# A change to a kernel

A Trainium2 kernel in raw Bass. Each change is traced through the code before it is run; then its result is given, and at the end why.

## The inputs

From the reference program:

~~~python
D_MODEL = 1024
BATCH = 1
SEQ = 256
DEPTH = 2
GRID_W = 64
CTX_LEN = 256
N_EVEN = (DEPTH + 1) // 2
N_ODD = DEPTH // 2
MIX_WIDTH = D_MODEL
DA_HEADS = 4
DA_DK = 64
DA_DV = 2 * DA_DK
MLA_HEADS = 4
MLA_NOPE = 128
MLA_ROPE = 64
MLA_V = 128
MLA_Q_LORA = 256
MLA_KV_LORA = 128
EV_IN = 3 * DA_HEADS * 2 * DA_DK + MLA_Q_LORA + MLA_KV_LORA + MLA_ROPE
NA_HEADS = 16
NA_DH = 64
NA_KH = 8
NA_KW = 16
D_FF = -(-8 * D_MODEL // (3 * 256)) * 256
ROPE_THETA = 10000.0
Q_BLOCK = 128
EPS = 1e-6
NEG_INF = -1e30
CHUNK = 64
PE_DIM = 256
M_HEADS = 4
M_DK = 256
M_DV = 256
M_QK = M_HEADS * M_DK
M_V = M_HEADS * M_DV
CONV_K = 4
R_HEADS = 4
R_DK = 256
R_DV = 512
R_QK = R_HEADS * R_DK
R_V = R_HEADS * R_DV
ROPE_BASE = 10000.0
D_FF_2 = 4 * D_MODEL
IN_SIZES = (M_QK, M_QK, M_V, M_V, M_HEADS, M_HEADS, R_QK, R_QK, R_V, R_V, D_MODEL, D_MODEL)
N_IN = M_QK * 2 + M_V * 2 + M_HEADS * 2 + R_QK * 2 + R_V * 2 + D_MODEL * 2
F_GATE_OFFSET = M_QK * 2 + M_V * 2 + M_HEADS
def setup_inputs(seed=0):
    out = dict(first_inputs(seed))
    for name, value in second_inputs(seed + 1).items():
        if name != "x":
            out[name + "_2"] = value
    return out
def setup_inputs(seed=0):
    import zlib
    import numpy as np
    out = dict(_drawn_inputs(seed))
    spreads = {}
    factors = {'da_q_g': 5.784,
     'da_k_g': 5.042,
     'da_lq1': 200.0,
     'da_lk1': 3.212,
     'da_lq2': 3.305,
     'mla_q_a_g': 8.0,
     'mla_kv_a_g': 5.48,
     'mla_q_g': 8.0,
     'mla_k_g': 8.0,
     'mla_kr_g': 8.0,
     'na_q_g': 8.0,
     'na_k_g': 8.0,
     'na_rpb': 5.832,
     'conv_b_2': 8.0,
     'm_norm_g_2': 3.234,
     'r_norm_g_2': 3.182,
     'b_ff2_2': 3.392,
     'norm3_g_2': 21.02,
     'b_ff1_2': 3.148}
    for name, (base, spread) in spreads.items():
        noise = np.random.default_rng([zlib.crc32(name.encode()), seed]).standard_normal(out[name].shape)
        drawn = base * np.exp(spread * noise) if base else spread * noise
        out[name] = __import__('jax').numpy.asarray(drawn.astype(out[name].dtype))
    for name, factor in factors.items():
        out[name] = (out[name] * factor).astype(out[name].dtype)
    return out
~~~

## The kernel

This version passes the check below. Parts that the changes do not touch are left out, as marked.

~~~python
from contextlib import ExitStack
import numpy as np
import concourse.bass as bass
from concourse import mybir
ALU = mybir.AluOpType
ACT = mybir.ActivationFunctionType
F32 = mybir.dt.float32
F32R = mybir.dt.float32r
AX_X = mybir.AxisListType.X
P = 128
D = 1024
KD = D // P
# ... lines 13 to 25 left out
R_H = 4
QK_SCALE = 1.0 / 16.0
NEG = -1e30
NC_ = 512
# ... lines 30 to 40 stand in the diff
REL_W = 2 * GRID_W - 1
COLS = [("cond", 2 * KD), ("mix_g", 2 * KD), ("ffn_g", 2 * KD), ("n1", 2 * KD), ("n2", 2 * KD), ("n3", 2 * KD),
# ... lines 43 to 49 stand in the diff
    for name, n in items:
        out[name] = (at, at + n)
        at += n
    return out, at
def tables():
    s, n = spans(TABS)
    t = np.zeros((P, n), np.float32)
# ... lines 57 to 63 stand in the diff
    ang = np.stack([(tok // GRID_W).astype(np.float32)[:, None] * inv,
                    (tok % GRID_W).astype(np.float32)[:, None] * inv], 1).astype(np.float32)
    by_tile = ang.reshape(TX, P, 2, half // 2).transpose(1, 0, 2, 3)
    put("cos", np.cos(by_tile))
    put("sin", np.sin(by_tile))
    inv2 = (np.float32(10000.0) ** (-np.arange(0, 256, 2, dtype=np.float32) / np.float32(256))).astype(np.float32)
    ang2 = (inv2[:, None] * tok.astype(np.float32)[None, :]).astype(np.float32)
    put("cosT", np.cos(ang2))
    put("sinT", np.sin(ang2))
    p = np.arange(P)
    s_of = np.concatenate([np.zeros(256), np.full(128, 128)])[None, :] + p[:, None]
    t_of = np.concatenate([np.arange(256), np.arange(128, 256)])[None, :] + 0 * p[:, None]
    lg = np.log(1.0 - np.exp2(-5.0 - np.arange(R_H)))
    put("decay", np.stack([np.where(t_of >= s_of, np.exp((t_of - s_of) * g), 0.0) for g in lg], 1))
    put("mask", np.where(t_of >= s_of, 0.0, NEG))
    put("ones", np.ones((P, P)))
    put("sel_h", np.repeat(np.eye(R_H)[:, :, None], P, 2))
# ... lines 81 to 84 left out
    def now(self, *step, by=1):
        self.count += by
        self.plan[(self.name, step)] = self.count
        return self.sem, by
    def after(self, *step):
        return self.sem, self.plan.get((self.name, step), 1)
# ... lines 91 to 124 left out
def build_program(nc, plan, ins, out):
    x_d, ctx_d, chunks_d, cols_d, rows_d, tabs_d, modb_d, rel_d, brows_d, bgate_d, wgate_d, nrows_d, pT_d = ins
    ctx = ExitStack()
    with ctx:
# ... lines 129 to 134 left out
        ts, ntabs = spans(TABS)
# ... lines 136 to 146 left out
        wlo_, _ = place("w_lo", RING * CHUNK, F32R, raw_at)
        whi_, _ = place("w_hi", HI_RING * CHUNK, F32R)
        xhi_, xhi_at = place("x_hi", 4096, F32R)
        xlo_, xlo_at = place("x_lo", 4096, F32R)
        free_a, _ = place("free_a", 4096, F32, xhi_at)
        free_b, _ = place("free_b", 4096, F32, xlo_at)
# ... lines 153 to 155 left out
        xnr_, _ = place("xn_r", 4 * D, F32R, xn_at)
        G = place("G", 4096)[0]
        SCR = place("SCR", 2048)[0]
# ... lines 159 to 166 left out
        bias_ = place("bias_ring", 2 * NC_)[0]
        bias_ring = bias_[:, :].rearrange("p (b n) -> p b n", b=2)
        modc = [bias_[:, l * 96:l * 96 + 96].rearrange("p (k c) -> p k c", c=2) for l in range(2)]
        mod_bias = bias_[:, 192:288].rearrange("p (l k) -> p l k", l=2)
# ... lines 171 to 175 left out
        BIGR, _ = place("BIGR", n_big, F32R, big_at)
# ... lines 177 to 179 left out
        PS = ctx.enter_context(nc.psum_tensor("PS", [P, 8, 512], F32))
        def col(name):
            return colt[:, cs[name][0]:cs[name][1]]
        def row(name):
            return rowt[:, rs[name][0]:rs[name][1]]
        def tab(name, parts=P):
            return tabt[0:parts, ts[name][0]:ts[name][1]]
        ident = tab("ident")
        def pair_of(t, n, k):
            return tuple(a[:, 0:k * n].rearrange("p (k t) -> p k t", k=k) for a in t)
# ... lines 190 to 213 left out
        mod_row_bufs = [SCR[:, :], big(8192, 2048)]
# ... lines 215 to 221 left out
        nk_ = big(2048, 4096).rearrange("p (t c) -> p t c", t=4)
        v["nv"] = big(6144, 4096).rearrange("p (t c) -> p t c", t=4)
        v["nqT"] = big(10240, 2048).rearrange("p (h t) -> p h t", h=8)
        v["nkT"] = free_a[:, :].rearrange("p (h t) -> p h t", h=8)
# ... lines 226 to 232 stand in the diff
        rg = big(0, 4096).rearrange("p (t c) -> p t c", t=2)
        conv_ins = [big(4096 + 1040 * i, 1036).rearrange("p (s t) -> p s t", s=4) for i in range(2)]
        rqkT = big(4096, 4096).rearrange("p (c t) -> p c t", c=16)
        rv = big(8192, 4096).rearrange("p (t c) -> p t c", t=2)
# ... lines 237 to 259 left out
        projected = ev("projected")
# ... lines 261 to 264 left out
        turned = ev("turned")
        copied_v, copied_s = ev("copied_v"), ev("copied_s")
# ... lines 267 to 270 left out
        cond_ready, mod_rows, mod_turned = ev("cond_ready"), ev("mod_rows"), ev("mod_turned")
# ... lines 272 to 287 left out
        def copy_plan():
# ... lines 289 to 295 left out
            add("mlac", 3, 4, parts(cT), kind="parts")
            add("mlakr", 1, 4, lambda b: v["krT"])
# ... lines 298 to 303 left out
            for l in range(2):
                add(("ym", l), 8, 2, parts(ymT), kind="parts")
                add(("yr", l), 16, 2, parts(yrT), kind="parts")
                add(("mg", l), 8, 2, parts(hT_b), kind="parts")
            return plan_
# ... lines 309 to 318 stand in the diff
            return col(key[0])[:, key[1] * 8 + k:key[1] * 8 + k + 1]
        def hT_of(key):
            return hT_b if key[0] == "n3" else hT[2]
        def banks_of(width, j, i):
# ... lines 323 to 329 left out
        def _(pe):
            reader = {}
            state = {"c": 0, "b": 0, "m": 0, "unturned": None}
            split = []
            def claim(*banks):
                for b in banks:
                    if b in reader:
                        pe.wait_ge(*reader.pop(b))
            def take_raw(st, l):
                c = state["c"]
                state["c"] += 1
                plan.setdefault(("first chunk", st, l), c)
                pe.wait_ge(*w_in[c % RING].after(c))
                return c, ring[:, c % RING, :].rearrange("p (k n) -> p k n", k=KC)
            def take_chunk(st, l, k_tiles=KC):
                c = state["c"]
                state["c"] += 1
                plan.setdefault(("first chunk", st, l), c)
# ... lines 348 to 350 left out
                return c, tuple(a.rearrange("p (k n) -> p k n", k=k_tiles) for a in (w_hi[:, hi_slot, :], w_lo[:, c % RING, :]))
            def used(c):
                projected.alias("used", c)
            def ends(mm, c, st, l, j, g=0):
                mm.then_inc(*projected.now(st, l, j, g))
                plan[("last chunk", st, l, j)] = c
            def product(o, lhs, rhs, start, stop, group=False):
                more = dict(skip_group_check=True) if group else {}
# ... lines 359 to 361 left out
            def tokens(pair):
                return lambda kt, t: tuple(a[:, kt, t * P:(t + 1) * P] for a in pair)
            def project_tok(st, l, n, k_tiles, lhs, groups=1, freed=stored, n0=0, biased=False, need=None, between=None,
                            width=NC_, tiles_of=None):
                for j in range(n0, n0 + n):
                    if biased:
                        plan[("bias", state["c"])] = state["b"]
                        state["b"] += 1
                    for kg in range(-(-k_tiles // KC)):
                        if need and j == n0:
                            pe.wait_ge(*need(kg))
                        c, w = take_chunk(st, l)
                        by_tile = tiles_of and j == n0 and kg == 0
                        if by_tile:
                            claim(*(b for g in range(groups) for b in (2 * (g % 2), 2 * (g % 2) + 1)))
                            for kt in range(KC):
                                pe.wait_ge(*copied_v.after(tiles_of, kt))
                                for b in range(2 * groups):
                                    mm = product(PS[:, b, 0:width], lhs(kt, b), [a[:, kt, 0:width] for a in w], kt == 0, False)
                            mm.then_inc(*projected.now(("chunk", c)))
                        elif tiles_of and j == n0:
                            pe.wait_ge(*copied_v.after(tiles_of, KD - 1))
                        for g in range(0 if by_tile else groups):
                            pair = (j * groups + g) % 2
                            if kg == 0:
                                claim(2 * pair, 2 * pair + 1)
                            for t in range(2):
                                for kt in range(KC * kg, min(KC * kg + KC, k_tiles)):
                                    mm = product(PS[:, 2 * pair + t, 0:width], lhs(kt, 2 * g + t),
                                                 [a[:, kt - KC * kg, 0:width] for a in w], kt == 0, kt == k_tiles - 1)
                            if kg == (k_tiles - 1) // KC:
                                ends(mm, c, st, l, j, g)
                                reader[2 * pair] = reader[2 * pair + 1] = freed.after(st, l, j, g)
                            elif g == groups - 1:
                                mm.then_inc(*projected.now(("chunk", c)))
                        used(c)
                        if between:
                            between(kg)
            def project_feat(st, l, n, rhs, freed, width=256, k_tiles=KD, n0=0, need=None, between=None, tiles_of=None):
                per = 512 // width
                for j in range(n0, n0 + n):
                    for kg in range(-(-k_tiles // KC)):
                        if need and j == n0:
                            pe.wait_ge(*need(kg))
                        c, w = take_chunk(st, l)
                        last = kg == (k_tiles - 1) // KC
                        by_tile = tiles_of and j == n0 and kg == 0
                        if by_tile:
                            claim(*(banks_of(width, j, i)[0] for i in range(4 // per)))
                            for kt in range(KC):
                                pe.wait_ge(*copied_v.after(tiles_of, kt))
                                for s in range(4):
                                    bank, at = banks_of(width, j, s // per)[0], s % per * width
                                    mm = product(PS[:, bank, at:at + width], [a[:, kt, s * P:(s + 1) * P] for a in w],
                                                 [a[:, kt, :] for a in rhs], kt == 0 and at == 0, False, True)
                        elif tiles_of and j == n0:
                            pe.wait_ge(*copied_v.after(tiles_of, KD - 1))
                        for s in range(0 if by_tile else 4):
# ... lines 420 to 425 left out
                            if last and at + width == 512:
                                mm.then_inc(*projected.now(st, l, j, s // per))
# ... lines 428 to 430 left out
                        else:
                            mm.then_inc(*projected.now(("chunk", c)))
# ... lines 433 to 439 left out
            def sum_of_squares(key, tiles, columns=False):
# ... lines 441 to 444 left out
                if columns:
                    for t in range(2):
                        mm = pe.matmul(PS[:, b, n + t:n + t + 1], acc[:, t * P:(t + 1) * P], tab("ones")[:, 0:1],
                                       start=True, stop=True)
                mm.then_inc(*sums_bc.now(key))
                reader[b] = std_ready.after(key)
            def root_of_squares(key, tiles, bank=7):
# ... lines 452 to 454 left out
                for t in range(tiles):
                    mm = pe.matmul(PS[:, bank, t:t + 1], acc[:, t * P:(t + 1) * P], tab("ones")[:, 0:1], start=True, stop=True)
                mm.then_inc(*sums_bc.now(key))
                pe.wait_ge(*rstd_diag.after(key))
                pe.matmul(PS[:, bank, 0:n], tab("ones"), sums[tiles][2][0], start=True, stop=True).then_inc(*rstd_bc.now(key))
                reader[bank] = scaled.after(key, KD - 1)
            def after_first(key):
                todo = [key]
                def between(kg):
# ... lines 464 to 466 left out
            def turn(key, nb, tiles, src, ready=None):
                kind = copies[key][4]
                for b in range(nb):
                    bank = turn_bank(key, b)
                    claim(bank)
                    for t in range(tiles):
                        if ready and b == 0:
                            pe.wait_ge(*ready(t))
                        mm = pe.transpose(PS[:, bank, t * P:(t + 1) * P], src(b, t), ident)
                    mm.then_inc(*turned.now(key, b))
                    if kind == "plain":
                        reader[bank] = (copied_s if b % 2 else copied_v).after(key, b)
                    else:
                        reader[bank] = copied_v.after(key, b)
            def turn_halves(key, nb, src):
                for b in range(nb):
                    bank = turn_bank(key, b)
                    claim(bank)
                    for t in range(4):
                        for half in range(2):
                            mm = pe.matmul(PS[64 * half:64 * half + 64, bank, t * P:(t + 1) * P], src(b, t, half), ident,
                                           start=True, stop=True, skip_group_check=True)
                    mm.then_inc(*turned.now(key, b))
                    reader[bank] = (copied_s if b % 2 else copied_v).after(key, b)
# ... lines 491 to 494 left out
            def copied(key, n=KD):
                return lambda kg: copied_v.after(key, min(KC * kg + KC, n) - 1)
            def attend(ph):
                us = units[ph]
                probT = probsT[ph].rearrange("p (b k) -> p b k", b=2)
                def scores(u):
# ... lines 501 to 504 left out
                    for i, mats in enumerate(d["scores"]):
                        for m, (a, b) in enumerate(mats):
                            mm = pe.matmul(PS[:, s + i, 0:d["nk"]], a, b, start=m == 0, stop=m == len(mats) - 1)
                    mm.then_inc(*scored.now(ph, u))
                    for i in range(n):
                        reader[s + i] = exp_ready.after(ph, u)
                def turn_probs(u):
                    _, b, _, slot = attention_banks(ph, u)
                    pe.wait_ge(*(exp_ready if ph == "mla" else probs_ready).after(ph, u))
                    claim(b)
                    for j in range(us[u]["nk"] // P):
# ... lines 516 to 519 left out
                        else:
                            prob = mix4[:, u % 2, :] if ph == "da" else probs[ph][:, slot, 0, :]
                            mm = pe.transpose(PS[:, b, keys], prob[:, keys], ident)
                    mm.then_inc(*probs_turned.now(ph, u))
                    reader[b] = probsT_ready.after(ph, u)
                def values(u):
# ... lines 526 to 535 left out
                    reader[b] = y_out.after(ph, u)
# ... lines 537 to 541 left out
                    if u >= 1:
                        values(u - 1)
                    turn_probs(u)
                values(len(us) - 1)
# ... lines 546 to 580 stand in the diff
            def mod_row(kg):
                if kg == 1:
                    mod_chunk()
                    mod_chunk()
            def lora(st, first, k_tiles, width):
                c, w = take_chunk(st, 0, 1)
                for t in range(4):
                    pair = t % 2
                    claim(2 * pair, 2 * pair + 1)
                    for half in range(2):
                        for kt in range(k_tiles):
                            at = kt * 2 * width + half * width
                            mm = product(PS[:, 2 * pair + half, 0:width], tokens(cT)(first + kt, t),
                                         [a[:, 0, at:at + width] for a in w], kt == 0, kt == k_tiles - 1)
                    ends(mm, c, st, 0, t)
                    reader[2 * pair] = reader[2 * pair + 1] = stored_s.after(st, 0, t, 0)
                used(c)
            def even_mixer():
                def ev_in(j, tiles_of=None, between=lambda kg: mod_chunk()):
# ... lines 600 to 604 left out
                turn("mlac", 3, 4, lambda b, t: zc[:, t, b * P:(b + 1) * P])
                turn_halves("mlakr", 1, lambda b, t, half: zc[:, t, 384:448])
                ev_in(2)
                pe.wait_ge(*copied_v.after("mlac", 2))
                pe.wait_ge(*copied_s.after("mlac", 2))
# ... lines 610 to 628 left out
                await_copies("mlakr", 1)
# ... lines 630 to 632 left out
            def swiglu(l, tiles):
# ... lines 634 to 638 left out
                for part, n in enumerate(FF_PARTS[l]):
                    project_feat("ffn_in", l, n, hT[tiles], n0=n0, tiles_of=tiles_of, between=between, width=width,
                                 freed=lambda j, i: (unit_acted if i < first_u else stored).after("ffn_in", l, j, i))
                    last = part == len(FF_PARTS[l]) - 1
                    project_feat("ffn_out", l, 2, ffT[l], n0=2 * part, k_tiles=2 * n, width=width,
                                 freed=updated("ffn_out", l), between=between if l or not last else None,
                                 need=lambda kg: hidden.after("ffn", l, 2 * n0 + min(KC * kg + KC, 2 * n) - 1))
# ... lines 646 to 651 left out
            for _ in range(4):
                mod_chunk()
            root_of_squares(("mix", 0), 4, 0)
            for _ in range(4):
# ... lines 656 to 673 left out
            project_feat("w_out", 1, 2, yT_na, freed=updated("w_out", 1), need=lambda kg: y_out.after("na", 16 * kg + 15))
# ... lines 675 to 707 left out
            for l in range(2):
# ... lines 709 to 718 left out
                mm.then_inc(*projected.now("gates", l, 0, 0))
# ... lines 720 to 756 left out
                for part in range(2):
                    project_feat("ff1", l, 4, hT[2], freed=evicted("ff1", l), n0=4 * part, need=need, between=between)
                    need = between = None
                    for nb in range(2):
                        for kg in range(4):
                            if nb == 0:
                                pe.wait_ge(*hidden.after("ff1", l, 4 * part + kg, 0))
                            c, w = take_chunk("ff2", l)
                            for s in range(4):
# ... lines 766 to 772 left out
                                if part == 1 and kg == 3 and at:
                                    mm.then_inc(*projected.now("ff2", l, nb, s // 2))
# ... lines 775 to 777 left out
                            else:
                                mm.then_inc(*projected.now(("chunk", c)))
# ... lines 780 to 782 left out
                for b in range(4):
# ... lines 784 to 789 left out
                    mm.then_inc(*projected.now("w_pe", l, 0, b))
# ... lines 791 to 799 left out
        def _(sp):
            def first(st, l):
# ... lines 802 to 804 left out
            sp.dma_start(tabt[:, 0:EARLY_TABS], tabs_d[:, 0:EARLY_TABS]).then_inc(*ident_in.now(by=16))
            sp.dma_start(mod_bias, modb_d).then_inc(*modb_in.now(by=16))
            for c in range(1, n_chunks):
# ... lines 808 to 810 left out
                if c == 2 * len(MOD_PARTS[0][0]) + 3:
                    sp.dma_start(tabt[:, EARLY_TABS:], tabs_d[:, EARLY_TABS:]).then_inc(*tab_in.now(by=16))
# ... lines 813 to 815 left out
                if c >= RING:
                    sp.wait_ge(*projected.after("used", c - RING))
                if c == first("w_out", 1) + AHEAD:
                    for part in range(2):
                        if part == 0:
                            sp.wait_ge(*projected.after("od_kv", 1, 3, 1))
# ... lines 822 to 851 left out
        def _(act):
# ... lines 853 to 857 left out
            state = {"split": 0}
            def split_to(last):
                while state["split"] < min(last + 1, len(chunks)):
                    i = state["split"]
                    n = chunks[i]
                    state["split"] += 1
                    act.wait_ge(*w_in[n % RING].after(n))
                    if i >= HI_RING:
                        act.wait_ge(*projected.after("used", chunks[i - HI_RING]))
                    act.activation(w_hi[:, i % HI_RING, :], ring[:, n % RING, :], ACT.Copy).then_inc(*hi_ready.now(n))
            def split_up_to(c):
                split_to(max(i for i, n in enumerate(chunks) if n <= c))
            def split_before(st, l):
                split_up_to(plan["first chunk", st, l] + AHEAD - 1)
            def split_for(st, l, j):
                split_up_to(plan["last chunk", st, l, j] + AHEAD)
            def copy_turned(key):
                nb, tiles, width, dst, kind = copies[key]
                for b in range(nb):
                    src = PS[:, turn_bank(key, b), 0:tiles * P]
                    if kind == "plain":
                        if b % 2:
                            act.wait_ge(*turned.after(key, b))
                            act.activation(dst(b), src, ACT.Copy).then_inc(*copied_s.now(key, b))
                    elif kind == "parts":
                        act.wait_ge(*turned.after(key, b))
                        act.activation(dst(b)[0], src, ACT.Copy).then_inc(*copied_s.now(key, b))
            def square(key, tiles, k):
                acc, _, sq = sums[tiles]
# ... lines 887 to 891 left out
            def tail(key, k, write=True):
                if write:
                    act.activation(hT_of(key)[0][:, k, :], X[:, 0, k, :], ACT.Copy,
# ... lines 895 to 916 left out
            def norm_mod(key, tiles, part, middle=None):
                l, kind = key[1], 0 if key[0] == "mix" else 3
                act.wait_ge(*mods_ready.after(l, part))
                def high(k):
                    act.wait_ge(*full_ready.after(key, k))
                    act.activation(hT[tiles][0][:, k, :], full[tiles][:, k, :], ACT.Copy).then_inc(*copied_s.now(key, k))
# ... lines 923 to 938 left out
            def attend(ph, at_unit=None):
                us = units[ph]
                probT = probsT[ph].rearrange("p (b k) -> p b k", b=2)
                def exps(u):
                    d = us[u]
                    s, _, _, slot = attention_banks(ph, u)
# ... lines 945 to 951 left out
                def copy_probs(u):
                    act.wait_ge(*probs_turned.after(ph, u))
                    act.activation(probT[:, u % 2, 0:us[u]["nk"]], PS[:, attention_banks(ph, u)[1], 0:us[u]["nk"]],
                                   ACT.Copy).then_inc(*probsT_ready.now(ph, u))
                exps(0)
                exps(1)
                for u in range(len(us)):
                    copy_probs(u)
                    if u + 2 < len(us):
# ... lines 961 to 972 stand in the diff
                        split_for("ffn_in", l, j)
                    else:
                        ffn_step(first + 4 + 2 * j + 4 * sum(j >= n for n in (4, 8)))
                    for i in range(1 if l else 2):
                        n = j if l else 2 * j + i
                        act.wait_ge(*projected.after("ffn_in", l, j, i))
# ... lines 979 to 981 left out
                                       ACT.Silu).then_inc(*unit_acted.now("ffn_in", l, j, i))
                    if l == 0 and j + 1 in (4, 8):
                        for n in range(2):
                            ffn_step(first + 4 + 2 * (j + 1 + n) + 4 * (j + 1 == 8))
# ... lines 986 to 1023 stand in the diff
                    split_to(first_ev + 7)
                    root(("dak", 1), 16, 64)
                act.wait_ge(*projected.after("uq", 0, t, 0))
                act.activation(q_l0[:, t, :].rearrange("p (s n) -> p s n", s=2), PS[:, 2 * (t % 2):2 * (t % 2) + 2, 0:384],
                               ACT.Copy).then_inc(*stored_s.now("uq", 0, t, 0))
            split_to(first_ev + 8)
            for t in range(4):
                act.wait_ge(*projected.after("ukv", 0, t, 0))
                pair = PS[:, 2 * (t % 2):2 * (t % 2) + 2, :].rearrange("p s (h a d) -> p s h a d", h=2, a=2)
# ... lines 1033 to 1047 stand in the diff
            copy_turned("daq")
            copy_turned("dak")
            attend("da")
            copy_turned("qn")
# ... lines 1052 to 1057 left out
            first = place_of[plan["first chunk", "w_out", 0]]
            copy_turned("y0")
            split_to(first + 2)
            for k in range(KD):
                act.wait_ge(*x_ready.after("w_out", 0, k // 4, k % 4))
# ... lines 1063 to 1071 stand in the diff
            for k in range(KD):
                if k % 4 == 0:
                    split_for("ffn_out", 0, 4 + k // 4)
                act.wait_ge(*x_ready.after("ffn_out", 0, 4 + k // 4, k % 4))
# ... lines 1076 to 1102 left out
            for l in range(2):
# ... lines 1104 to 1112 left out
                for j in range(4):
# ... lines 1114 to 1117 left out
                    for s in range(4):
                        at = 1024 * (j % 2) + 256 * s
                        ins = act.activation(conv_in[:, s, 3:259], SCR[:, at:at + 256], ACT.Identity,
                                             bias=col("b_mqk")[:, l * 16 + j * 4 + s:l * 16 + j * 4 + s + 1])
                    link(ins, unit_acted, "mqk", l, j, 0)
                    for s in range(4):
                        ch = j * 4 + s
                        ins = act.activation(mqkT[:, ch, :], conv_in[:, s, 0:256], ACT.Identity,
                                             bias=col("conv_b")[:, l * 16 + ch:l * 16 + ch + 1],
                                             scale=col("conv_w")[:, l * 64 + ch:l * 64 + ch + 1])
# ... lines 1128 to 1134 left out
                act.activation(small[:, 24:32], PS[:, 5, 0:8], ACT.Copy).then_inc(*gate_cols.now(l))
                in_place("mo", l, 2, mo, ACT.Sigmoid)
                rope_in = SCR[:, 0:1024].rearrange("p (s t) -> p s t", s=4)
                for j in range(4):
                    split_for("rqk", l, j)
                    act.wait_ge(*scaled.after("rqk", l, j))
                    for s in range(4):
                        ins = act.activation(rope_in[:, s, :], rope_in[:, s, :], ACT.Identity,
                                             bias=col("b_rqk")[:, l * 16 + j * 4 + s:l * 16 + j * 4 + s + 1])
# ... lines 1144 to 1178 left out
                for b in range(4):
                    act.wait_ge(*projected.after("w_pe", l, 0, b))
                    act.activation(pw[:, 2 * b:2 * b + 2, :], PS[:, b, :].rearrange("p (s t) -> p s t", s=2),
                                   ACT.Copy).then_inc(*tok_acted.now("w_pe", l, b))
# ... lines 1183 to 1198 left out
        def _(dve):
# ... lines 1200 to 1231 left out
            def add_square(key, tiles, k):
                acc, _, sq = sums[tiles]
# ... lines 1234 to 1284 left out
            def rms_sums(key, x4, sq, by_act=False):
                _, t, g, d = x4.shape
# ... lines 1287 to 1294 left out
            def rms_scale(key, x4, gains):
                _, t, g, d = x4.shape
# ... lines 1297 to 1307 left out
            def rope(x5, t, tmp):
                g = x5.shape[1]
                cos = bc(tab("cos").rearrange("p (t r j) -> p t r j", t=2, r=2)[:, t], [P, g, 2, 16])
                sin = bc(tab("sin").rearrange("p (t r j) -> p t r j", t=2, r=2)[:, t], [P, g, 2, 16])
# ... lines 1312 to 1314 left out
                dve.tensor_tensor(a, x1, cos, ALU.mult)
                dve.tensor_tensor(b, x2, sin, ALU.mult)
                dve.tensor_tensor(c, x1, sin, ALU.mult)
                link(dve.tensor_tensor(d, x2, cos, ALU.mult))
# ... lines 1319 to 1322 left out
            def attend(ph, at_unit=None):
# ... lines 1324 to 1337 left out
                def norms(u):
# ... lines 1339 to 1343 left out
                    if ph == "na":
                        link(dve.reciprocal(r, stat[:, o:o + 1]))
                        dve.tensor_scalar(diag[:, u % 2, :], ident, r, None, ALU.mult).then_inc(*probs_ready.now(ph, u))
# ... lines 1347 to 1374 left out
                outs(len(us) - 1)
            def pair_view(pair):
                return PS[:, 2 * pair:2 * pair + 2, :]
            def modulation(l, part):
# ... lines 1379 to 1385 stand in the diff
                    m = modc[l][:, 4 * j0:4 * (j0 + n), :]
                    bias = mod_bias[:, l, 4 * j0:4 * (j0 + n)].unsqueeze(2).to_broadcast([P, 4 * n, 2])
                    ins = dve.tensor_tensor(m, PS[:, 4, 8 * j0:8 * (j0 + n)].rearrange("p (k c) -> p k c", c=2), bias, ALU.add)
                    link(ins, *((mod_stored, l, part) if j0 == runs[-1] else (vec_chain,)))
                for kind, name in ((1, "mix_g"), (4, "ffn_g")):
                    if 2 * kind + 1 not in js:
                        continue
                    m = modc[l][:, kind * 8:kind * 8 + 8, :]
                    g = col(name)[:, l * 8:l * 8 + 8].unsqueeze(2).to_broadcast([P, 8, 2])
                    link(dve.scalar_tensor_tensor(m, m, 1.0, g, ALU.add, ALU.mult))
                link(dve.memset(small[:, 17:18], 0.0), mods_ready, l, part)
            def residual(st, l, kind, j0=0, key=None, before_bank=None):
# ... lines 1398 to 1402 left out
                for j in range(2):
                    for i in range(2 if l else 4):
# ... lines 1405 to 1409 left out
                        dve.wait_ge(*projected.after(st, l, j0 + j, i))
# ... lines 1411 to 1427 left out
            def store(st, l, n, groups, dst, n0=0):
                for j in range(n0, n0 + n):
                    if st != "ev_in":
                        lo_for(st, l, j)
                    for g in range(groups):
                        pair = (j * groups + g) % 2
                        o = dst(j, g)
                        dve.wait_ge(*projected.after(st, l, j, g))
                        dve.tensor_copy(o, pair_view(pair)[:, :, 0:o.shape[2]]).then_inc(*stored.now(st, l, j, g))
            def swiglu(l, tiles, key):
                width = tiles * P
                n0 = 0
                at = 0 if l else place_of[plan["first chunk", "ffn_in", 0]]
                for part, n in enumerate(FF_PARTS[l]):
                    for j in range(n0, n0 + n):
# ... lines 1443 to 1447 left out
                        for i in range(1 if l else 2):
# ... lines 1449 to 1453 left out
                            dve.wait_ge(*projected.after("ffn_in", l, j, u))
# ... lines 1455 to 1461 left out
                    if l == 0 and part == 2:
                        modulation(1, 0)
# ... lines 1464 to 1470 left out
            dve.memset(cond, 0.0)
# ... lines 1472 to 1476 left out
            ev = place_of[plan["first chunk", "ev_in", 0]]
# ... lines 1478 to 1576 left out
            state = {"b": 0}
            def biased(st, l, n, dst, n0=0):
                for j in range(n0, n0 + n):
# ... lines 1580 to 1582 left out
                    dve.wait_ge(*projected.after(st, l, j, 0))
# ... lines 1584 to 1614 left out
            for l in range(2):
                inverse_root(("n1", l), 2, True)
                rstd = sums[2][1]
                def scale(st, j, bank, o):
                    lo_for(st, l, j)
                    dve.wait_ge(*projected.after(st, l, j, 1))
# ... lines 1621 to 1625 left out
                dve.wait_ge(*projected.after("gates", l, 0, 0))
# ... lines 1627 to 1659 left out
                cosT, sinT = (bc(tab(n), [P, 2, 256]) for n in ("cosT", "sinT"))
# ... lines 1661 to 1736 left out
                for j in range(2):
                    lo_for("w_bm", l, j)
                    dve.wait_ge(*projected.after("w_bm", l, j, 0))
# ... lines 1740 to 1745 left out
                for j in range(2):
                    lo_for("w_br", l, j)
                    dve.wait_ge(*projected.after("w_br", l, j, 0))
# ... lines 1749 to 1753 left out
                def update(st, key, add):
                    dve.wait_ge(x_ready.sem, x_ready.count)
                    before = []
                    for j in range(2):
                        for i in range(2):
                            if i == 0:
                                lo_for(st, l, j)
                            dve.wait_ge(*projected.after(st, l, j, i))
# ... lines 1762 to 1791 left out
                for n in range(6):
                    if n < 4:
# ... lines 1794 to 1800 left out
                        dve.wait_ge(*projected.after("pe_g", l, n // 2, n % 2))
# ... lines 1802 to 1815 left out
def weight_chunks(w):
    k, n = w.shape
    kg, nb = -(-k // (KC * P)), -(-n // NC_)
# ... lines 1819 to 1831 left out
def lay_out(i):
# ... lines 1833 to 1877 left out
    rows = [i["da_q_g"], i["da_k_g"], i["da_lq1"], i["da_lq2"], i["da_lk1"], i["da_lk2"], i["da_out_g"],
# ... lines 1879 to 1899 left out
    for _ in range(2):
# ... lines 1901 to 1906 left out
~~~

## The check

Each version is built for the chip and then run in the instruction-level simulator with its race detector on. The run must end, and the outputs must be finite and agree with the reference within bounds. A version can fail by a data race, a semaphore race, a deadlock, NaN or inf, wrong values, a read of memory that it has not written, or a refusal by the build. The simulator fills memory that was never written with NaN and refuses most reads of bytes that still belong to an earlier tile.

## Change 1, to the kernel above

~~~diff
--- before.py
+++ after.py
@@ -30,11 +30,15 @@
 KC = 4
 CHUNK = KC * NC_
 FF_PARTS = ((4, 4, 3), (11,))
-MOD_PARTS = (((0, 1, 2, 3), (4, 5, 10, 11, 6, 7), (8, 9)), (tuple(range(12)),))
+MOD_PARTS = (((0, 1, 2, 3), (4, 5, 6, 7, 10, 11), (8, 9)), (tuple(range(12)),))
+MOD_PACKS = [(0, (0, 1, 2, 3)), (0, (4, 5, 6, 7)), (0, (10, 11)), (0, (8, 9)),
+             (1, (0, 1, 2, 3)), (1, (4, 5, 6, 7)), (1, (8, 9, 10, 11))]
+PACK = 4
+COND_W = 32 + 2 * (PACK - 1)
 MOD_SEQ = [(l, j) for l in range(2) for part in MOD_PARTS[l] for j in part]
 EV_C = 448
-MOD_BANKS = 3
-EARLY_TABS = 258
+MOD_BANKS = 2
+EARLY_TABS = 264
 RING = 4
 HI_RING = 3
 AHEAD = HI_RING - 1
@@ -43,7 +47,7 @@
         ("b_mqk", 32), ("b_rqk", 32), ("conv_w", 128), ("conv_b", 32), ("b_ff1", 64), ("b_ff2", 2 * KD), ("fin_g", KD)]
 ROWS = [("da_q_g", 64), ("da_k_g", 64), ("lq", 128), ("lk", 128), ("da_out_g", 128), ("mla_q_a_g", 256),
         ("mla_kv_a_g", 128), ("mla_q_g", 192), ("mla_k_g", 128), ("mla_kr_g", 64), ("na_q_g", 64), ("na_k_g", 64)]
-TABS = [("ident", 128), ("sel_c", 2), ("ones", 128), ("cos", 64), ("sin", 64), ("cosT", 256), ("sinT", 256),
+TABS = [("ident", 128), ("sel_c", 2 * PACK), ("ones", 128), ("cos", 64), ("sin", 64), ("cosT", 256), ("sinT", 256),
         ("decay", 4 * 384), ("mask", 384), ("sel_h", 4 * 128)]
 def spans(items):
     at, out = 0, {}
@@ -57,7 +61,7 @@
     def put(name, a):
         t[:a.shape[0], s[name][0]:s[name][1]] = a.reshape(a.shape[0], -1)
     put("ident", np.eye(P))
-    put("sel_c", np.arange(P)[:, None] % 32 == np.arange(2)[None, :])
+    put("sel_c", np.arange(P)[:, None] % 32 == np.arange(2 * PACK)[None, :])
     tok = np.arange(SEQ)
     half = DA_DK // 2
     inv = (np.float32(10000.0) ** (-np.arange(0, half, 2, dtype=np.float32) / np.float32(half))).astype(np.float32)
@@ -226,7 +230,7 @@
         v["rel"] = [free_b[:, :].rearrange("p (t h k) -> p t h k", t=2, h=NA_H // 2),
                     big(2048, 4096).rearrange("p (t h k) -> p t h k", t=2, h=NA_H // 2)]
         diag = bias_[:, 288:544].rearrange("p (b k) -> p b k", b=2)
-        cond = bias_[:, 544:800].rearrange("p (k c) -> p k c", c=32)
+        cond = bias_[:, 544:544 + KD * COND_W].rearrange("p (k c) -> p k c", c=COND_W)
         yT_na = pair_of((xnr_[:, 0:2048], xnr_[:, 2048:4096]), 256, 8)
         units = attention_units(v)
         mqkT = big(0, 4096).rearrange("p (c t) -> p c t", c=16)
@@ -309,10 +313,8 @@
         copies = copy_plan()
         def turn_bank(key, b):
             return 5 + b if key in ("mlac", "mlakr") else 4 + b % 4
-        def mod_rows_of(l, j):
-            n = MOD_SEQ.index((l, j))
-            early = l == 0 and j not in MOD_PARTS[0][2]
-            return mod_row_bufs[0 if early else 1][:, (n % 4) * 512:(n % 4) * 512 + 512]
+        def mod_rows_of(n):
+            return mod_row_bufs[0 if n < 3 else 1][:, (n % 4) * 512:(n % 4) * 512 + 512]
         def gain_of(key, k):
             if key == "out":
                 return col("fin_g")[:, k:k + 1]
@@ -546,35 +548,43 @@
             def mod_turn():
                 if state["unturned"] is None:
                     return
-                l, j = state["unturned"]
+                n = state["unturned"]
                 state["unturned"] = None
+                js = MOD_PACKS[n][1]
                 claim(4)
-                pe.wait_ge(*mod_rows.after(l, j))
-                rows = mod_rows_of(l, j)
+                pe.wait_ge(*mod_rows.after(n))
+                rows = mod_rows_of(n)
+                by_row = PS[:, 4, 0:96].rearrange("p (j s c) -> p j s c", s=4, c=2)
+                sel = tab("sel_c")[:, 0:2 * len(js)].rearrange("p (j c) -> p j c", c=2)
                 for s in range(4):
-                    at = 8 * j + 2 * s
-                    mm = pe.matmul(PS[:, 4, at:at + 2], rows[:, s * P:s * P + P], tab("sel_c"), start=True, stop=True)
-                mm.then_inc(*mod_turned.now(l, j))
+                    mm = pe.matmul(by_row[:, js[0]:js[-1] + 1, s, :], rows[:, s * P:s * P + P], sel, start=True, stop=True)
+                mm.then_inc(*mod_turned.now(n))
             def mod_chunk():
-                n, kg = divmod(state["m"], 2)
-                if n >= len(MOD_SEQ):
+                seq, kg = divmod(state["m"], 2)
+                if seq >= len(MOD_SEQ):
                     mod_turn()
                     return
                 state["m"] += 1
-                l, j = MOD_SEQ[n]
+                l, j = MOD_SEQ[seq]
+                n = next(n for n, (layer, js) in enumerate(MOD_PACKS) if layer == l and j in js)
+                i, last = MOD_PACKS[n][1].index(j), len(MOD_PACKS[n][1]) - 1
                 b = 5 + n % MOD_BANKS
-                if kg == 0:
+                first = i == 0 and kg == 0
+                if first:
                     mod_turn()
                     claim(b)
                 c, w = take_raw("mod", l)
+                at = 2 * (PACK - 1 - i)
                 for kt in range(4):
-                    mm = pe.matmul(PS[32 * kt:32 * kt + 32, b, :], cond[:, 4 * kg + kt, :], w[:, kt, :],
-                                   start=kg == 0, stop=kg == 1, skip_group_check=True)
-                mm.then_inc(*projected.now("mod", l, j, kg))
+                    mm = pe.matmul(PS[32 * kt:32 * kt + 32, b, :], cond[:, 4 * kg + kt, at:at + 32], w[:, kt, :],
+                                   start=first, stop=i == last and kg == 1, skip_group_check=True)
+                if i == last and kg == 1:
+                    mm.then_inc(*projected.now("mod", n))
+                    reader[b] = mod_rows.after(n)
+                    state["unturned"] = n
+                else:
+                    mm.then_inc(*projected.now(("chunk", c)))
                 used(c)
-                if kg == 1:
-                    reader[b] = mod_rows.after(l, j)
-                    state["unturned"] = (l, j)
             def mod_end(l, part):
                 mod_turn()
                 reader[4] = mod_stored.after(l, part)
@@ -961,12 +971,11 @@
                         exps(u + 2)
                     if at_unit:
                         at_unit(u)
-            def modulation(l, j):
-                n = MOD_SEQ.index((l, j))
-                act.wait_ge(*projected.after("mod", l, j, 1))
+            def modulation(n):
+                act.wait_ge(*projected.after("mod", n))
                 if n >= 4:
-                    act.wait_ge(*mod_turned.after(*MOD_SEQ[n - 4]))
-                act.activation(mod_rows_of(l, j), PS[:, 5 + n % MOD_BANKS, :], ACT.Copy).then_inc(*mod_rows.now(l, j))
+                    act.wait_ge(*mod_turned.after(n - 4))
+                act.activation(mod_rows_of(n), PS[:, 5 + n % MOD_BANKS, :], ACT.Copy).then_inc(*mod_rows.now(n))
             def swiglu(l, tiles):
                 for j in range(11):
                     if l:
@@ -986,38 +995,32 @@
             def ffn_step(at):
                 split_to(at + 1)
                 n = (at - first - 4) // 2
-                if 1 <= n <= 12:
-                    modulation(1, n - 1)
+                if n in (4, 8, 12):
+                    modulation(3 + n // 4)
                 split_to(at + 2)
             act.wait_ge(*cols_in.after())
             act.wait_ge(*const_ready.after())
-            act.activation(cond[:, :, 0:2], col("cond").rearrange("p (k c) -> p k c", c=2),
+            act.activation(cond[:, :, 2 * (PACK - 1):2 * PACK], col("cond").rearrange("p (k c) -> p k c", c=2),
                            ACT.Silu).then_inc(*cond_ready.now())
             act.wait_ge(*x_in.after())
             for k in range(KD):
                 square(("mix", 0), 4, k)
-            modulation(0, 0)
-            modulation(0, 1)
             first_ev = place_of[plan["first chunk", "ev_in", 0]]
             root_mod(("mix", 0), 4)
-            modulation(0, 2)
-            modulation(0, 3)
+            modulation(0)
             split_to(first_ev)
             norm_mod(("mix", 0), 4, 0, lambda: split_to(first_ev + 1))
             split_to(first_ev + 2)
-            modulation(0, 4)
             root("cq", 4, 256)
             root("ckv", 4, 128)
             split_to(first_ev + 3)
             root("kr", 4, 64)
             split_to(first_ev + 4)
-            modulation(0, 5)
             copy_turned("mlac")
             root(("daq", 0), 16, 64)
             split_to(first_ev + 5)
             root(("daq", 1), 16, 64)
             split_to(first_ev + 6)
-            modulation(0, 10)
             root(("dak", 0), 16, 64)
             for t in range(4):
                 if t == 2:
@@ -1033,15 +1036,14 @@
                 for a, dst in ((0, k_l0), (1, mv_l0)):
                     ins = act.activation(dst[:, t].rearrange("p (s h) d -> p s h d", s=2), pair[:, :, :, a, :], ACT.Copy)
                 ins.then_inc(*stored_s.now("ukv", 0, t, 0))
-            modulation(0, 11)
+            modulation(1)
             act.wait_ge(*stored_s.after("ukv", 0, 3, 0))
             act.activation(xn_[:, 0:3072], q_l0.rearrange("p t c -> p (t c)"), ACT.Square).then_inc(*squared.now("mlaq"))
             split_to(first_ev + 9)
             root("mlaq", 16, 192)
             act.activation(xn_[:, 0:2048], k_l0.rearrange("p t h d -> p (t h d)"), ACT.Square).then_inc(*squared.now("mlak"))
             root("mlak", 16, 128)
-            modulation(0, 6)
-            modulation(0, 7)
+            modulation(2)
             split_to(first_ev + 11)
             act.wait_ge(*lam_logit.after())
             act.activation(small[:, 20:22], small[:, 18:20], ACT.Exp).then_inc(*lam_exp.now())
@@ -1063,9 +1065,8 @@
                 square(("ffn", 0), 4, k)
                 if k == 3:
                     split_to(first + 3)
-                    modulation(0, MOD_PARTS[0][2][0])
                     split_to(first + 4)
-            modulation(0, MOD_PARTS[0][2][1])
+            modulation(3)
             root_mod(("ffn", 0), 4)
             norm_mod(("ffn", 0), 4, 2, lambda: split_to(first + 5))
             swiglu(0, 4)
@@ -1379,7 +1380,8 @@
                 if l == 0:
                     dve.wait_ge(*modb_in.after())
                 js = sorted(MOD_PARTS[l][part])
-                dve.wait_ge(*mod_turned.after(l, MOD_PARTS[l][part][-1]))
+                dve.wait_ge(*mod_turned.after(max(n for n, (layer, _) in enumerate(MOD_PACKS)
+                                                  if layer == l and n <= (0, 2, 3)[part] + 6 * l)))
                 runs = [j for j in js if j - 1 not in js]
                 for j0 in runs:
                     n = next(i for i in range(1, 13) if j0 + i not in js)
~~~

### Trace

1. The hunks in order.
- Constants: `MOD_PARTS[0][1]` becomes (4,5,6,7,10,11). `MOD_PACKS` has seven packs, `COND_W` is 38, `MOD_BANKS` goes from 3 to 2, and `EARLY_TABS` becomes 264.
- `sel_c` widens from 2 to 8 columns, in `TABS` and in `tables`.
- `cond` becomes `bias_[:, 544:848]`, eight k tiles of 38 columns.
- `mod_rows_of` is indexed by pack.
- PE: `mod_turn` turns a whole pack into bank 4. `mod_chunk` accumulates a whole pack in bank 5 + n % 2, claims only at the pack's first chunk, and signals `projected("mod", n)` at its last.
- ACT: `modulation(n)` evicts one pack. Its calls become 0, 1, 2, 3 and, in `ffn_step`, 4 to 6.
- DVE: `modulation` waits on a pack number.

2. Space and tables. `ident` 128 + `sel_c` 8 + `ones` 128 = 264, equal to `EARLY_TABS`. `cond` ends at 544 + 304 = 848, inside the 1024 columns of `bias_`. `diag` ends at 544, so there is no overlap. The other columns of `cond` are zeroed by `dve.memset(cond, 0.0)`, and ACT writes columns 6:8. That closes.

3. Does the shifted window put each j in its own rows? For i = 0, `at` = 6, and window 6:38 has the values in columns 0 and 1. For i = 1, `at` = 4 and they sit in columns 2 and 3. For i = 3, `at` = 0 and they sit in columns 6 and 7. The window end 6 + 32 = 38 stays in bounds. The other rows receive zero, so a pack of four fills rows 0..7 of each quadrant. `sel_c` column q sums rows with p % 32 == q over the four quadrants. For two-member packs, `sel` takes 4 columns. The arithmetic is right if the bank is undisturbed.

4. Flags. `start=first` is true for the four matmuls kt = 0..3 of chunk (i = 0, kg = 0), one per quadrant. The zero region is bank × quadrant (the Trainium skill, PSUM page), so each quadrant is cleared once. All later chunks use start false and add wherever the bit is set. This works only while no other write lands in that bank between a pack's first and last chunk.

5. Turning. `by_row[:, js[0]:js[-1]+1, s, :]` needs consecutive js: (0..3), (4..7), (10,11), (8,9) and (8..11) all are. Addresses are 8j + 2s + c, the old ones. The matmul output is strided, with as many elements as `sel` has columns. Legal as far as the printed rules show.

6. Row buffers. n = 0, 1, 2 use `SCR` slots 0 to 2; n = 3 uses slot 3 of the `big` buffer; n = 4..6 use slots 0..2 there. No slot of one buffer repeats. The `n - 4` wait is harmless.

7. DVE waits. Layer 0: limits 0, 2 and 3 give packs 0, 2 and 3. Layer 1, part 0: limit 6 gives pack 6. Each is the last pack of its part, and PE turns packs in order, so the wait covers them.

8. Who else writes banks 5 and 6 while a pack is open? Pack 0 spans the first eight `mod_chunk()` calls. The printed `root_of_squares(("mix", 0), 4, 0)` among them uses bank 0. No clash shows there.

9. Pack 1 is n = 1, so its bank is 5 + 1 % 2 = 6. Its chunks are sequence chunks 8..15, the first of them issued through `between=lambda kg: mod_chunk()` inside `ev_in`. In `even_mixer`, `turn("mlac", 3, 4, ...)` comes before `ev_in(2)`. `turn_bank` gives `5 + b`: banks 5, 6, 7. Is pack 1 open at that point? Lines 600 to 604 are left out, so the count has to come from the old version, whose PE calls are unchanged.

10. Lower bound. Old ACT ran `modulation(0, 5)` before `copy_turned("mlac")`. Row 5 was sequence 5, bank 5 + 5 % 3 = 7. Had its first chunk followed the turn, `claim(7)` would have waited on `copied_v` of mlac b = 2, which needs the ACT copy that is issued only after `modulation(0, 5)`: a cycle. Had only its second chunk followed, the turn would have overwritten bank 7 between them. The old version passes, so chunks 8..11 all precede the turn.

11. Upper bound. Old ACT ran `modulation(0, 10)` after `copy_turned("mlac")`. Row 10 was sequence 6, bank 5. Had both its chunks preceded the turn, `claim(5)` for mlac b = 0 would have waited on `mod_rows` of (0, 10), which ACT does after waiting for `turned("mlac", 0)`: again a cycle. So fewer than 14 chunks precede the turn. Pack 1 needs 16, so in the new version it is half accumulated in bank 6 when the turn runs.

12. What happens then? `claim(6)` in `turn` finds no entry for the open pack, because `reader[b] = mod_rows.after(n)` is set only at its end. The four `pe.transpose` calls write `PS[:, 6, 0:512]`, the entire bank. The partial sums of rows j = 4 and 5 are gone. The next `mod_chunk` has `first` false, so it makes no claim and adds its products to transposed `zc` data (or overwrites where bits are clear). No order of execution avoids this, since both are matmul-class writes on one in-order PE queue.

13. Is that next accumulation also a race? ACT and DVE read bank 6 for mlac b = 1. The `mlakr` turn claims bank 5, covering `copied_v` of b = 0 only. The explicit waits on `copied_v.after("mlac", 2)` stand after `ev_in(2)`, whose `between` issues the chunk. A chain through `stored` or the lo-part wait of `take_chunk` may order it, but those DVE lines are left out. A race is possible, not shown.

14. Result of the corruption: pack 1 evicts finite garbage through `modulation(1)` and `mod_turn` into `modc[0]` for j = 4..7. These are the mixer gate (kind 2) and the FFN shift (kind 3) of layer 0, and they feed the residual and the output. All values are finite, since `zc` is finite.

15. Remaining places. Pack 2 uses bank 5, pack 3 bank 6. Packs 4..6 run in `ffn_in`/`ffn_out` steps, where the printed projections use banks through `banks_of`, left out. Nothing worse appears.

16. Weighing. The overwrite of the open pack in bank 6 is certain on every schedule. The unclaimed write beside the copies of mlac b = 1 may be reported as a race earlier, but an unseen wait may cover it. The forecast is wrong values, with a data race as the nearest alternative.

Verdict before the run: it gives wrong values (chance of passing: 6 in 100).

### Result

The version failed with a data race.

~~~text
PsumBankConflict: PSUM bank conflict (core 0): PE WRITE(PS) and the earlier Activation READ(PS) both use PSUM bank 6, partitions 0-31, and nothing orders them: the earlier instruction is Activation instruction #46 and engine PE is only synchronized with Activation instructions through #45.
Prior Instruction I-15748 : ACT Activation wait:S[turned]>=2 out=[dt.float32r@xn_r_58_set+512:[[4096, 128], [1, 512]]] in=[dt.float32@PS_set+3072:[[4096, 128], [1, 512]], 0, 1, 0] func=ActivationFunctionType.Copy  update:S[copied_s]++1
Current Instruction I-434 :  PE Matmult wait:S[w_in1]>=80 out=[dt.float32@PS_set+3072:[[4096, 32], [1, 512]]] in=[dt.float32@raw_49_set+2048:[[8192, 128], [1, 512]], dt.float32@bias_ring_68_set+546:[[1024, 128], [1, 32]]] start_tensor_calc=False stop_tensor_calc=False tile_size=(128, 32) tile_position=(0, 0) 
~~~

## Trying a fix

Steps 11 to 13 found it. `PS` offset 3072 is bank 6; the Activation wait `S[turned]>=2` is the copy of mlac b = 1. The PE operand at `bias_ring` 546 is 544 plus `at` = 2, hence pack 1's third member. The mlac turns must keep off bank 6.

~~~diff
--- before.py
+++ after.py
@@ -313,5 +313,5 @@
         copies = copy_plan()
         def turn_bank(key, b):
-            return 5 + b if key in ("mlac", "mlakr") else 4 + b % 4
+            return 5 + 2 * (b % 2) if key in ("mlac", "mlakr") else 4 + b % 4
         def mod_rows_of(n):
             return mod_row_bufs[0 if n < 3 else 1][:, (n % 4) * 512:(n % 4) * 512 + 512]
~~~

The mlac turns take banks 5, 7, 5 and mlakr takes 5, so pack 1 keeps bank 6 for all eight chunks. Turn b = 2 now claims bank 5 and waits for the DVE copy of b = 0, which needs only turn 0 and the ACT copy. The DVE copy likely uses `turn_bank` too. The main risks are an unseen user of an open pack's bank and an unseen user of the moved `SCR` slots. Chance of passing: 77 in 100.

The patched version passed the check.

The pass confirms that keeping the mlac and mlakr turns off bank 6 cures the fault; the patched version was not run on a chip. The patch adds waits: turn b = 2 waits for the copies of b = 0, and the mlakr turn for those of b = 2, where it waited for b = 0 before. That the DVE copy uses `turn_bank`, and needs only turn 0 and the ACT copy, was a guess at left-out lines.

## Why change 1 failed

Two engines' accesses to one PSUM bank × quadrant must be ordered, as the message and the Trainium skill's PSUM page require. An open sum also keeps its value only while nothing else overwrites its elements or clears their written-bits, which a first matmul does over the whole bank in each quadrant that it writes. Before the change each row closed after two chunks and the next began with `claim(b)`; row 10 so claimed bank 5 after the turn. On a chip the overwrite would lie in PE program order, and an overlapping read and write would also collide (not run).

The trace in hindsight. Step 13 named the pair, then said "A race is possible, not shown", supposing that a chain through `stored` or `take_chunk` might order it. Step 16 then ranked the overwrite first, though values are compared only after a run that the race detector stops.

The printed code weighed against that chain. `take_raw` waits only on `w_in`, and `claim` is skipped. The waits on `copied_v` and `copied_s` of "mlac" 2 follow `ev_in(2)`. ACT issues `split_to(first_ev + 4)` before `copy_turned("mlac")`. With two chunks per j, the chunk of `ev_in(2)` before this mod chunk is first_ev + 4, so its high part implies nothing about the ACT copy of b = 1. The lo-part wait is in lines left out; it is the message that shows that it gives no such order, since PE is synchronized with Activation only through #45.

Steps 9 to 12 hold: a third member with kg = 0 is sequence chunk 12, which fits a bound of at least 12 and fewer than 14 chunks before the turn. The overwrite in step 12 is absent from the patched version, whose "mlac" and "mlakr" turns leave bank 6 alone.

To carry over. When a PSUM accumulation is lengthened over several interleaved chunks with a claim only at the first, list every other user of its bank × quadrants while it is open. Check both the lost partial sums and the next unclaimed matmul against readers on other engines, which the race detector reports before any value is compared.
